# A change to a kernel

A Trainium2 kernel in Tile for eight cores. Each change is traced through the code before it is run; then its result is given, and at the end why.

## The inputs

From the reference program:

~~~python
D_MODEL = 1024
BATCH = 1
SEQ = 1024
DEPTH = 1
MEM_LEN = 256
N_MLSTM_HEADS = 4
MLSTM_HEAD_DIM = 128
MLSTM_WIDTH = N_MLSTM_HEADS * MLSTM_HEAD_DIM
CONV_WIDTH = 4
MLSTM_CHUNK = 128
N_DIFF_HEADS = 4
DIFF_QK_DIM = 64
DIFF_V_DIM = 2 * DIFF_QK_DIM
DIFF_WIDTH = N_DIFF_HEADS * DIFF_V_DIM
Q_BLOCK = 128
N_MEM_HEADS = 4
MEM_HEAD_DIM = 128
MEM_WIDTH = N_MEM_HEADS * MEM_HEAD_DIM
MIX_WIDTH = MLSTM_WIDTH + DIFF_WIDTH + MEM_WIDTH
IN_WIDTHS = (MLSTM_WIDTH, MLSTM_WIDTH, MLSTM_WIDTH,
             2 * N_DIFF_HEADS * DIFF_QK_DIM, 2 * N_DIFF_HEADS * DIFF_QK_DIM, DIFF_WIDTH, DIFF_WIDTH,
             MEM_WIDTH, MEM_WIDTH)
IN_WIDTH = 4608
NORM_EPS = 1e-6
kernel_name = 'hybrid_mlstm_diffattn_memxattn'
_first_inputs = setup_float32
_narrow_inputs = setup_float32
~~~

The reference program's inputs, by name, type and shape, before any split over the cores:

~~~text
x: bfloat16 [1, 1024, 1024]
mem: bfloat16 [1, 256, 1024]
norm_g: bfloat16 [1, 1024]
w_in: bfloat16 [1, 1024, 4608]
conv_w: bfloat16 [1, 4, 512]
conv_b: bfloat16 [1, 512]
wq_m: bfloat16 [1, 4, 128, 128]
wk_m: bfloat16 [1, 4, 128, 128]
wv_m: bfloat16 [1, 4, 128, 128]
w_if: bfloat16 [1, 1536, 8]
b_if: bfloat16 [1, 8]
mnorm_g: bfloat16 [1, 512]
skip_m: bfloat16 [1, 512]
lam_q1: bfloat16 [1, 64]
lam_k1: bfloat16 [1, 64]
lam_q2: bfloat16 [1, 64]
lam_k2: bfloat16 [1, 64]
dnorm_g: bfloat16 [1, 512]
mem_norm_g: bfloat16 [1, 1024]
w_mem_kv: bfloat16 [1, 1024, 1024]
w_out: bfloat16 [1, 1536, 1024]
final_g: bfloat16 [1024]
~~~

## The kernel

This version passes the check below. Parts that the changes do not touch are left out, as marked.

~~~python
from collections import deque
from concourse import mybir, bass
from concourse.libnrt import PhysicalAddress, get_dma_mask_from_physical, logical_to_physical_core_id
from concourse.masks import make_identity
BF = mybir.dt.bfloat16
F32 = mybir.dt.float32
ALU = mybir.AluOpType
ACTF = mybir.ActivationFunctionType
AX = mybir.AxisListType
ENG = mybir.EngineType
GROUPS = [list(range(8))]
NEG = -1.0e30
EPS = 1e-6
HF = (slice(0, 512), slice(512, 1024))
def input_shard_spec():
    return {"x": (None, ("core_a", "core_b", "hbm"), None)}
def bc(ap, shape):
    return ap.to_broadcast(shape)
class Ctx:
    pass
class Banks:
    def __init__(self, nc, ps, wsb, hT, bufs):
        self.bufs = bufs
        self.nc, self.ps, self.wsb, self.hT, self.q = nc, ps, wsb, hT, deque()
    def bank(self, name, shape=(128, 512), dt=F32):
        return self.ps.tile(list(shape), dt, name=name, tag="b", bufs=self.bufs)
    def add(self, cost, fn):
        self.q.append((cost, fn))
    def fill(self, t):
        while self.q and t > 0:
            cost, fn = self.q.popleft()
            fn()
            t -= cost
    def projB(self, i, evac, name):
        for hf in range(2):
            box = []
            def step(k, hf=hf, box=box):
                if k == 0:
                    box.append(self.bank("%s%d" % (name, hf)))
                self.nc.tensor.matmul(box[0][:], self.wsb[:, i, k], self.hT[:, k, HF[hf]], start=(k == 0), stop=(k == 7))
            for k in range(8):
                self.add(0.263, lambda k=k, step=step: step(k))
            self.add(0, lambda hf=hf, box=box: evac(hf, box[0]))
    def projA(self, i, evac, name):
        for g in range(2):
            box = []
            def step(c, k, g=g, box=box):
                if not box:
                    box.append(self.bank("%s%d" % (name, g), (128, 4, 128)))
                t0 = (4 * g + c) * 128
                self.nc.tensor.matmul(box[0][:, c], self.hT[:, k, t0:t0 + 128], self.wsb[:, i, k],
                                      start=(k == 0), stop=(k == 7))
            for c in range(4):
                for k in range(8):
                    self.add(0.066, lambda c=c, k=k, step=step: step(c, k))
            self.add(0, lambda g=g, box=box: evac(g, box[0]))
    def silu2(self, i, th, z, name):
        def evac(h, p):
            self.nc.scalar.activation(out=th[:, HF[h]], in_=p[:], func=ACTF.Tanh, scale=0.5)
            self.nc.vector.scalar_tensor_tensor(out=z[:, HF[h]], in0=th[:, HF[h]], scalar=1.0, in1=p[:],
                                                op0=ALU.add, op1=ALU.mult)
        self.projB(i, evac, name)
def out_x(nc, g):
    g.po = [g.B.bank("po%d" % hf) for hf in range(2)]
    for hf in range(2):
        nc.tensor.matmul(g.po[hf][:], g.ident[:], g.xs[:, HF[hf]], start=True, stop=False)
def out_mm(nc, g, src, r0, w0):
    for r in range(4):
        for hf in range(2):
# ... lines 70 to 78 stand in the diff
    nc.vector.tensor_scalar(ss2[:, 2:3], ss2[:, 0:1], 1.0 / 1024, EPS, ALU.mult, ALU.add)
    nc.scalar.activation(out=junk[:, HF[1]], in_=po[1][:], func=ACTF.Square, accum_out=ss2[:, 1:2])
    nc.scalar.activation(out=ss2[:, 3:4], in_=ss2[:, 1:2], func=ACTF.Sqrt, scale=1.0 / 1024, bias=ss2[:, 2:3])
    nc.vector.tensor_tensor(out=pf[:, HF[1]], in0=po[1][:], in1=fgb[:, HF[1]], op=ALU.mult)
    nc.vector.reciprocal(ss2[:, 4:5], ss2[:, 3:4])
    nc.scalar.activation(out=yo[:, HF[0]], in_=pf[:, HF[0]], func=ACTF.Copy, scale=ss2[:, 4:5])
    nc.vector.tensor_scalar(yo[:, HF[1]], pf[:, HF[1]], ss2[:, 4:5], None, ALU.mult)
def first_proj(nc, g, hook):
    cc, hT4, p0 = g.cc, g.hT4, g.p0
    for c in range(4):
        cc.wait_inc(cc.sems[c], g.inc, acquire=[hT4[:, 2 * c:2 * c + 2]])
    xp = [g.B.bank("p0_ps%d" % hf) for hf in range(2)]
    for k, hf in [(k, hf) for k in range(6) for hf in range(2)] + [(6, 0), (7, 0), (6, 1), (7, 1)]:
        if k == 6 and hf == 0:
            hook()
        nc.tensor.matmul(xp[hf][:], g.wsb[:, 0, k], g.hT[:, k, HF[hf]], start=(k == 0), stop=(k == 7))
    nc.scalar.copy(p0[:, 4:516], xp[0][:])
    nc.scalar.copy(p0[:, 516:1028], xp[1][:])
def mem_setup(nc, g):
    mss, mem, mn, memT, gT_, prmT, B, junk, ident = g.mss, g.mem, g.mn, g.memT, g.gT_, g.prmT, g.B, g.junk, g.ident
    for a in range(2):
        nc.scalar.activation(out=junk[:], in_=mem[:, a], func=ACTF.Square, accum_out=mss[:, a:a + 1])
    nc.vector.memset(g.wg[:], 0.0)
    nc.vector.memset(g.p0[:, 0:4], 0.0)
    nc.vector.tensor_scalar(g.brow[:], bc(g.identf[0:8, 7:8], [8, 512]), 0.5, None, ALU.mult)
    nc.vector.tensor_scalar(mss[:, 0:2], mss[:, 0:2], 1.0 / 1024, EPS, ALU.mult, ALU.add)
    nc.scalar.activation(out=mss[:, 2:4], in_=mss[:, 0:2], func=ACTF.Sqrt)
    nc.scalar.activation(out=g.warm[:, 0:1], in_=g.warm[:, 1:2], func=ACTF.Tanh)
# ... lines 107 to 116 left out
    nc.tensor.transpose(pt_ps[:], g.prm[:], ident[0:8, 0:8])
    nc.scalar.copy(prmT[:], pt_ps[:])
    for j in range(4):
        nc.vector.tensor_scalar(g.diagw[:, j], ident[:], prmT[:, j:j + 1], 0.5, ALU.mult, ALU.mult)
    nc.vector.tensor_scalar(g.mgh[:], prmT[:, 4:6], 0.5, None, ALU.mult)
    for a in range(2):
        nc.vector.tensor_tensor(out=memT[:, :, a * 128:(a + 1) * 128], in0=mps[a][:],
                                in1=bc(gT_[:, 8:16].unsqueeze(2), [128, 8, 128]), op=ALU.mult)
    g.warm_pe(2, B.bank("wpm"))
def kernel(tc, ins, outs):
# ... lines 127 to 133 left out
    with tc.sbuf_pool(name="pool", bufs=1) as pool:
        def sb(shape, dt, name):
            return pool.tile(shape, dt, name=name)
# ... lines 137 to 141 left out
        nc.scalar.dma_start(out=prg[0:8, :], in_=ins["norm_g"][0].rearrange("(k p) -> k p", p=128))
        nc.scalar.dma_start(out=prg[8:16, :], in_=ins["mem_norm_g"][0].rearrange("(k p) -> k p", p=128))
        prm = sb([8, 128], BF, "prm")
        nc.vector.memset(prm[:], 0.0)
# ... lines 146 to 158 stand in the diff
        load_w(0)
        load_w(1)
        wm = sb([128, 3, 128], BF, "wm")
        wif = sb([128, 3, 8], BF, "wif")
        warm = sb([128, 2], F32, "warm")
        nc.vector.memset(warm[:], 1.0)
        nc.scalar.activation(out=warm[:, 0:1], in_=warm[:, 1:2], func=ACTF.Sqrt)
        ident = sb([128, 128], BF, "ident")
        make_identity(nc, ident[:])
        identf = sb([128, 128], F32, "identf")
        nc.gpsimd.tensor_copy(identf[:], ident[:])
        nc.gpsimd.dma_start(out=prm[0:4, :], in_=ins["conv_w"][0][:, bass.ds(hcol, 128)])
        for r, n in ((4, "mnorm_g"), (5, "skip_m"), (6, "dnorm_g"), (7, "conv_b")):
            nc.gpsimd.dma_start(out=prm[r:r + 1, :], in_=ins[n][:, bass.ds(hcol, 128)])
        maskT = sb([128, 128], BF, "maskT")
        nc.vector.memset(maskT[:], 0.0)
        nc.gpsimd.affine_select(out=maskT[:], in_=maskT[:], compare_op=ALU.is_ge, fill=NEG, base=0,
# ... lines 176 to 181 left out
        hT = sb([128, 8, 1024], BF, "hT")
        hT4 = hT[:].rearrange("p k (r t) -> p k r t", t=128)
        prmT = sb([128, 8], F32, "prmT_sb")
        mss = sb([128, 6], F32, "mss")
        memT = sb([128, 8, 256], BF, "memT")
        mn = [sb([128, 1024], BF, "mn%d" % a) for a in range(2)]
        wT = sb([128, 3, 128], BF, "wT")
        wg = sb([128, 2, 16], BF, "wg")
        diagw = sb([128, 4, 128], BF, "diagw")
        brow = sb([8, 512], BF, "brow")
        mgh = sb([128, 2], F32, "mgh")
        p0 = sb([128, 1028], BF, "p0")
        recv = sb([128, 8, 16], F32, "recv")
        ycall = sb([128, 8, 128], BF, "ycall")
        half = (slice(0, 64), slice(64, 128))
        w_out_sb = sb([128, 12, 1024], BF, "w_out_sb")
        fgb = sb([128, 1024], BF, "fgb")
# ... lines 199 to 209 stand in the diff
                nc.scalar.activation(out=junk[:, 0:512], in_=xs[:, 0:512], func=ACTF.Square, accum_out=ssa[:, 0:1])
                nc.vector.scalar_tensor_tensor(out=junk[:, 512:], in0=xs[:, 512:], scalar=1.0, in1=xs[:, 512:],
                                               op0=ALU.mult, op1=ALU.mult, accum_out=ssa[:, 1:2])
                nc.vector.tensor_scalar(ssa[:, 1:2], ssa[:, 1:2], 1.0 / 1024, EPS, ALU.mult, ALU.add)
                nc.scalar.activation(out=ssa[:, 2:3], in_=ssa[:, 0:1], func=ACTF.Sqrt, scale=1.0 / 1024, bias=ssa[:, 1:2])
                nc.vector.reciprocal(ssa[:, 3:4], ssa[:, 2:3])
                wps = B.bank("wps")
                def warm_pe(n, wps):
                    for _ in range(n):
                        nc.tensor.matmul(wps[:], ident[:], xs[:, 0:512], start=True, stop=True)
                for hf in range(2):
                    nc.vector.tensor_scalar(xn[:, HF[hf]], xs[:, HF[hf]], ssa[:, 3:4], None, ALU.mult)
                warm_pe(3, wps)
                pg_ps = B.bank("pg_ps", (128, 16), BF)
                nc.tensor.transpose(pg_ps[:], prg[:], ident[0:16, 0:16])
                nc.scalar.copy(gT_[:], pg_ps[:])
                xT = []
                for c in range(4):
                    p = B.bank("xT%d" % c, (128, 2, 128), BF)
                    for k in range(2):
                        nc.tensor.transpose(p[:, k], xn[:, (2 * c + k) * 128:(2 * c + k + 1) * 128], ident[:])
                    xT.append(p)
                warm_pe(5, wps)
                if True:
                    for c in range(4):
                        sl = slice(2 * c, 2 * c + 2)
                        nc.vector.tensor_tensor(out=mine[:, sl], in0=xT[c][:],
                                                in1=bc(gT_[:, sl].unsqueeze(2), [128, 2, 128]), op=ALU.mult)
                        inc = cc.remote_dma_broadcast_einops(hT4[:, sl], mine[:, sl], remote_sem=cc.sems[c],
                                                             repeat="R p k f -> S p k R f")
                    trig0 = cc.triggers[0]
            def after_bcast(dma):
                tc.add_manual_dep(dma.ins, trig0.ins.name, SYNC_DEP, reason="queue behind gather")
                return dma
            def load_tail(trig):
                ds = [nc.sync.dma_start(out=w_out_sb[:, 4 * i:4 * i + 4], in_=rows(ins["w_out"][0][i * 512:(i + 1) * 512, :], 4))
                      for i in (2, 0, 1)]
                ds.append(nc.sync.dma_start(out=fgb[:], in_=ins["final_g"][:].unsqueeze(0).to_broadcast([128, 1024])))
                for d in ds:
                    tc.add_manual_dep(d.ins, trig.ins.name, SYNC_DEP, reason="queue order")
            for n, v in list(locals().items()):
                setattr(g, n, v)
            def send_y(r):
                cc.remote_dma_broadcast_einops(yall[:], yT[:], remote_sem=cc.sems[r + 4], rearrange="R f S t -> S f R t")
            def mul_yc():
# ... lines 255 to 262 stand in the diff
                    g.B = Banks(nc, g.ps, wsb, hT, 8)
                    mlstm_arm(tc, nc, ins, g, ap)
            with cmp.Else():
                with tc.sbuf_pool(name="dpool", bufs=1) as ap, tc.psum_pool(name="dps", bufs=1) as g.ps:
                    g.B = Banks(nc, g.ps, wsb, hT, 4)
                    diff_arm(tc, nc, ins, g, ap)
            if True:
                for arm in tc.SwitchCoreId([ENG.Pool], n=128):
# ... lines 271 to 274 left out
                    if rank != 0:
                        cc.remote_dma(yy[:, rank], yo[:], remote_sem=cc.sems[7 + rank], pid=pa.pnc, routing_id=pa.rid,
                                      dma_engine_mask=get_dma_mask_from_physical(arm.pa.phys, d))
                    else:
                        cc.wait_entry_barrier(synchronizes=[yy[:]])
                        for r in range(1, 8):
                            n = bin(get_dma_mask_from_physical(phys(r), d)).count("1")
                            cc.wait_inc(cc.sems[7 + r], n, acquire=[yy[:, r]])
        with tc.If(pid == 0):
            nc.scalar.dma_start(out=out[0, 0:128, :], in_=yo[:])
            for r in (1, 2, 3, 4, 5, 6, 7):
                eng = nc.sync if r % 2 else nc.scalar
                eng.dma_start(out=out[0, r * 128:(r + 1) * 128, :], in_=yy[:, r])
def mlstm_arm(tc, nc, ins, g, pool):
    cc = g.cc
    sb = lambda shape, dt, name: pool.tile(shape, dt, name=name)
    ident, identf, maskT, wm, wg, memT, mgh = g.ident, g.identf, g.maskT, g.wm, g.wg, g.memT, g.mgh
    recv, yT, ycall, hT, xm = g.recv, g.yT, g.ycall, g.hT, g.p0
    SC = 128.0 ** -0.5
    B = g.B
    bank, add, fill, mm = B.bank, B.add, B.fill, nc.tensor.matmul
    bsel = sb([128, 8], BF, "bsel")
    nc.sync.dma_start(out=bsel[:], in_=ins["b_if"][:, :].to_broadcast([128, 8]))
    for j, n in enumerate(("wq_m", "wk_m", "wv_m")):
        g.after_bcast(nc.sync.dma_start(out=wm[:, j], in_=ins[n][0][bass.ds(g.head, 1), :, :].rearrange("o d e -> d (o e)")))
    g.after_bcast(nc.sync.dma_start(out=g.wif[:], in_=ins["w_if"][0].rearrange("(j c) g -> c j g", c=512)[bass.ds(g.hcol, 128)]))
    g.after_bcast(g.load_w(3))
# ... lines 302 to 308 stand in the diff
    nc.gpsimd.memset(onesf[:], 1.0)
    zf = sb([128, 128], F32, "zf")
    nc.gpsimd.memset(zf[:], 0.0)
    tri = sb([128, 128], F32, "tri")
    nc.gpsimd.affine_select(out=tri[:], in_=onesf[:], compare_op=ALU.is_ge, fill=0.0, base=0,
                            pattern=[[1, 128]], channel_multiplier=-1)
    selc = sb([40, 8, 128], BF, "selc")
    nM2 = sb([40, 128], BF, "nM2")
    nc.gpsimd.memset(selc[:], 0.0)
    nc.gpsimd.memset(nM2[:], 0.0)
    for r0 in (0, 32):
        nc.gpsimd.tensor_copy(selc[r0:r0 + 8], bc(identf[r0:r0 + 8, r0:r0 + 8].unsqueeze(2), [8, 8, 128]))
# ... lines 321 to 323 left out
    xcv = sb([128, 1024], BF, "xcv")
    thc = sb([128, 1024], BF, "thc")
    gsb = sb([128, 8, 16], F32, "gsb")
    kn = sb([128, 8, 128], BF, "kn")
    va = sb([128, 8, 129], BF, "va")
# ... lines 329 to 338 stand in the diff
    vm = sb([128, 2, 129], BF, "vm")
    nc.gpsimd.memset(vm[:, :, 128:129], 1.0)
    mxn = sb([128, 8], F32, "mxn")
    dgm = sb([128, 8, 128], BF, "dgm")
    pT = sb([128, 2, 1024], BF, "pT")
    ocn = sb([128, 8, 128], BF, "ocn")
    rdc = sb([128, 8], F32, "rdc")
    ycT = sb([128, 8, 128], BF, "ycT")
    warm2 = sb([128, 1], F32, "warm2")
    def q_rows(lhs, rhs, evac, name):
        for h in range(2):
            def go(h=h):
                p = bank("%s%d" % (name, h), (128, 4, 128))
                for c in range(4):
                    mm(p[:, c], lhs(4 * h + c), rhs(4 * h + c), start=True, stop=True)
                evac(h, p)
            add(0.27, go)
    def q_cols(w, src, evac, name):
        for hf in range(2):
            def go(hf=hf):
                p = bank("%s%d" % (name, hf))
                mm(p[:], w, src[:, HF[hf]], start=True, stop=True)
                evac(hf, p)
            add(0.263, go)
    def act_copy(dst, scale=1.0):
        return lambda h, p: nc.scalar.activation(out=dst(h), in_=p[:], func=ACTF.Copy, scale=scale)
    def dve_copy(dst, scale=1.0):
        return lambda h, p: nc.vector.tensor_scalar(dst(h), p[:], scale, None, ALU.mult)
# ... lines 367 to 372 stand in the diff
            cv.append(p)
# ... lines 374 to 438 stand in the diff
        gts = sb([128, 16], F32, "gts")
        R_ = sb([128, 9], F32, "R_")
        nc.vector.memset(R_[:, 0:1], 0.0)
        nc.vector.memset(P_[:, 0:1], 0.0)
        nc.vector.tensor_reduce(out=gts[:], in_=recv[:, 0:4].rearrange("p r f -> p f r"), axis=AX.X, op=ALU.add)
        gt2 = gts[:].rearrange("p (c a) -> p c a", a=2)
        f_ap, i_ap = gt2[:, :, 1], gt2[:, :, 0]
# ... lines 446 to 479 stand in the diff
        nc.vector.tensor_copy(cmx[:], bc(Lm[:, 127:128], [8, 128]))
        fill(0.8)
# ... lines 482 to 494 stand in the diff
        nc.vector.tensor_copy(nM2[0:8, :], nM[:])
        nc.vector.tensor_tensor(out=nM2[32:40, :], in0=nM[:], in1=nM2[0:8, :], op=ALU.subtract)
        E = sb([128, 4, 8], F32, "E")
        Ee = sb([128, 4, 8], F32, "Ee")
        nc.vector.tensor_tensor(out=E[:, 0], in0=u, in1=R_[:, 1:9], op=ALU.subtract)
        nc.vector.tensor_tensor(out=E[:, 1], in0=R_[:, 0:8], in1=R_[:, 1:9], op=ALU.subtract)
# ... lines 501 to 520 stand in the diff
            p = bank("sc_ps%d" % h, (128, 4, 128))
            for c in range(4):
# ... lines 523 to 534 stand in the diff
                nc.vector.tensor_copy(Cf[:, 0], k)
            else:
                nc.vector.scalar_tensor_tensor(out=Cf[:, c], in0=Cf[:, c - 1], scalar=dec[:, c:c + 1], in1=k,
                                               op0=ALU.mult, op1=ALU.add)
            nc.gpsimd.tensor_copy(Cb[:, c], Cf[:, c])
        def w_go(h):
            nc.vector.tensor_tensor(out=W[:, 4 * h:4 * h + 4], in0=scp[h][:], in1=D[:, 4 * h:4 * h + 4], op=ALU.mult)
        def mst_go(a, hf):
            st = bank("mst%d_%d" % (a, hf))
            mm(st[:], kmT[:, a * 128:(a + 1) * 128], qcT[:, HF[hf]], start=True, stop=False)
            mm(st[:], ones_bf[:], dgm[:].rearrange("p c t -> p (c t)")[:, HF[hf]], start=False, stop=True)
            nc.scalar.activation(out=pT[:, a, HF[hf]], in_=st[:], func=ACTF.Exp)
        def av_go(c0):
            cs = range(c0, min(c0 + 3, 8))
            n = len(cs)
            p = bank("oc%d" % c0, (128, 3, 129))
            for c in cs:
                for a in range(2):
# ... lines 553 to 614 stand in the diff
        nc.vector.tensor_scalar(hs[:, 2], hs[:, 0], 1.0 / 128, None, ALU.mult)
        nc.vector.scalar_tensor_tensor(out=hs[:, 3], in0=hs[:, 2], scalar=-1.0, in1=hs[:, 2], op0=ALU.mult, op1=ALU.mult)
        nc.vector.scalar_tensor_tensor(out=hs[:, 3], in0=hs[:, 1], scalar=1.0 / 128, in1=hs[:, 3], op0=ALU.mult, op1=ALU.add)
        nc.vector.tensor_tensor(out=rd[:, 2], in0=s_, in1=s_, op=ALU.mult)
        nc.vector.scalar_tensor_tensor(out=rd[:, 2], in0=rd[:, 2], scalar=0.25, in1=hs[:, 3], op0=ALU.mult, op1=ALU.mult)
        nc.vector.tensor_scalar(rd[:, 2], rd[:, 2], 0.0, EPS, ALU.max, ALU.add)
        nc.scalar.activation(out=rd[:, 3], in_=rd[:, 2], func=ACTF.Sqrt)
# ... lines 622 to 630 stand in the diff
            nc.vector.tensor_scalar(yn[:, c], ht[:, c], hs[:, 2, c:c + 1], rd[:, 5, c:c + 1], ALU.subtract, ALU.mult)
            nc.scalar.activation(out=yn[:, 4 + c], in_=ht[:, 4 + c], func=ACTF.Identity, scale=rd[:, 5, 4 + c:5 + c],
# ... lines 633 to 645 stand in the diff
def diff_arm(tc, nc, ins, g, pool):
    cc = g.cc
    sb = lambda shape, dt, name: pool.tile(shape, dt, name=name)
    ident, p0, yT, ycall, half = g.ident, g.p0, g.yT, g.ycall, g.half
    B = g.B
    bank, add, fill, mm = B.bank, B.add, B.fill, nc.tensor.matmul
    lv = sb([128, 4, 64], BF, "lv")
    for j, n in enumerate(("lam_q1", "lam_k1", "lam_q2", "lam_k2")):
# ... lines 654 to 659 stand in the diff
    lm = sb([128, 4], F32, "lm")
    dg = sb([128, 1], F32, "dg")
    mask = sb([128, 128], BF, "mask")
    nc.gpsimd.memset(mask[:], 0.0)
    nc.gpsimd.affine_select(out=mask[:], in_=mask[:], compare_op=ALU.is_ge, fill=NEG, base=0,
# ... lines 665 to 667 left out
    va = sb([128, 8, 128], BF, "vda")
    kT = sb([128, 1024], BF, "kTd")
    on = sb([128, 8, 128], BF, "on")
    nmx = sb([128, 8, 2], F32, "nmx")
    ls = sb([128, 8, 2], F32, "ls")
    rl = sb([128, 8, 2], F32, "rl")
# ... lines 674 to 680 stand in the diff
        nc.scalar.activation(out=P[j][:, m, 0:n], in_=src, func=ACTF.Exp, bias=nmx[:, j, m:m + 1], accum_out=ls[:, j, m:m + 1])
    def S(j):
        t = slice(4 + j * 128, 4 + (j + 1) * 128)
        n = (j + 1) * 128
        P[j] = pool.tile([128, 2, 1024], BF, name="P%d" % j, tag="P", bufs=3)
        tile_ = None
        for m in range(2):
# ... lines 688 to 693 left out
            for g0 in range(0, n, 512):
                g1 = min(g0 + 512, n)
                mm(dst[:, g0:g1], p0[h, t], kT[h, g0:g1], start=True, stop=(g1 < n))
            mm(dst[:, n - 128:n], ident[:], mask[:], start=False, stop=True)
            if j >= 4:
                nc.vector.tensor_reduce(out=nmx[:, j, m:m + 1], in_=dst[:, 0:n], axis=AX.X, op=ALU.max, negate=True)
                exp_go(j, m, dst[:, 0:n], n)
        if j < 4:
            nc.vector.tensor_reduce(out=nmx[:, j], in_=tile_[:, :, 0:n], axis=AX.X, op=ALU.max, negate=True)
            for m in range(2):
                exp_go(j, m, tile_[:, m, 0:n], n)
    def C(j):
# ... lines 706 to 708 left out
        nc.gpsimd.tensor_scalar(dcs[j][:], ident[:], cf[:, j:j + 1], 1.0, ALU.mult, ALU.mult)
# ... lines 710 to 732 left out
    def Y2(j0, j1):
        op = bank("op%d" % j0, (128, 4, 128), BF)
        for j in range(j0, j1):
            nc.tensor.transpose(op[:, j - j0], on[:, j], ident[:])
        nc.vector.scalar_tensor_tensor(out=yT[:, j0:j1], in0=op[:, 0:j1 - j0], scalar=dg[:],
                                       in1=zd[:, j0 * 128:j1 * 128].rearrange("p (c t) -> p c t", t=128),
                                       op0=ALU.mult, op1=ALU.mult)
    def send_zc():
        cc.remote_dma_broadcast_einops(ycall[:], zc[:].rearrange("p (c t) -> p c t", t=128), remote_sem=cc.sems[5],
                                       rearrange="R f S t -> S f R t")
    with tc.manual_schedule(engines={ENG.PE, ENG.Activation, ENG.DVE, ENG.Pool}):
        nc.scalar.activation(out=g.warm[:, 0:1], in_=g.warm[:, 1:2], func=ACTF.Tanh)
        pt_ps = bank("prmT", (128, 8), BF)
        nc.tensor.transpose(pt_ps[:], g.prm[:], ident[0:8, 0:8])
        nc.scalar.copy(g.prmT[:], pt_ps[:])
        cc.wait_inc(cc.sems[4], 8, acquire=[g.recv[:]])
        first_proj(nc, g, lambda: None)
        def k_ev(h, p):
            if h:
                nc.vector.tensor_scalar(kT[:, HF[h]], p[:], 0.125, None, ALU.mult)
            else:
                nc.scalar.activation(out=kT[:, HF[h]], in_=p[:], func=ACTF.Copy, scale=0.125)
        B.projB(1, k_ev, "k_ps")
        fill(100)
        for j in range(2):
            nc.vector.tensor_tensor(out=lp[:, j], in0=lv[:, 2 * j], in1=lv[:, 2 * j + 1], op=ALU.mult)
        nc.vector.tensor_reduce(out=lm[:, 0:2], in_=lp[:], axis=AX.X, op=ALU.add)
        nc.scalar.activation(out=lm[:, 0:2], in_=lm[:, 0:2], func=ACTF.Exp)
        nc.vector.tensor_scalar(lm[:, 2:3], lm[:, 1:2], lm[:, 0:1], -0.2, ALU.subtract, ALU.add)
        nc.vector.tensor_scalar(dg[:], g.prmT[:, 6:7], 0.5 * 0.8, None, ALU.mult)
# ... lines 763 to 770 stand in the diff
            if 0 <= j - 1 < 8:
                C(j - 1)
            fill(FA[j])
            if 0 <= j - 2 < 8:
                T(j - 2)
            fill(FA[j])
            if 0 <= j - 3 < 8:
                A(j - 3)
            if j == 8:
                fill(100)
# ... lines 781 to 784 left out
            elif j > 8:
# ... lines 786 to 788 left out
        nc.scalar.activation(out=dj[:, 0:1], in_=lm[:, 0:1], func=ACTF.Sqrt)
        out_x(nc, g)
        g.mul_yc()
        out_mm(nc, g, g.yc, 0, 8)
        g.wait_y()
        out_mm(nc, g, g.yall, 4, 4)
        out_final(nc, g)
~~~

## The check

Each version is built for the chip and then run in the instruction-level simulator with its race detector on. The run must end, and the outputs must be finite and agree with the reference within bounds. A version can fail by a data race, a semaphore race, a deadlock, NaN or inf, wrong values, a read of memory that it has not written, or a refusal by the build. The simulator fills memory that was never written with NaN and refuses most reads of bytes that still belong to an earlier tile. Tile gives a tile its slot at its first write; tiles of one tag take their slots in the order in which the code first writes them, while other ready work may be reordered; a deadlock over slots is found when the kernel is built. The race detector takes semaphore waits and drains, with what follows from them, as order. Queue order serves between TensorE's matmuls and transposes, except in the row-tile case below; on another engine it does not order a compute instruction's write after an earlier compute instruction's read, whatever the distance. It also counts as data races, when nothing orders them, two engines on one PSUM bank and 32-partition quadrant, reads included; two matmuls from different row tiles of one tiling mode into one bank and quadrant; and two Pool instructions in which different Q7 cores both read or both write the same 16 partitions, the cores being counted from each operand's start partition. A wait on an engine's compute instruction covers its earlier compute instructions. Most reads of SBUF or PSUM bytes last written under another tensor's name are refused, padding included.

## Change 1, to the kernel above

~~~diff
--- before.py
+++ after.py
@@ -70,9 +70,10 @@
             nc.tensor.matmul(g.po[hf][:], src[:, r0 + r], g.w_out_sb[:, w0 + r, HF[hf]], start=False, stop=False)
 def out_final(nc, g):
     po, fgb, junk, yo = g.po, g.fgb, g.junk, g.yo
+    nc.vector.tensor_tensor(out=g.ym[:], in0=g.yall[:, 0:4], in1=g.zall[:, 4:8], op=ALU.mult)
     for hf in range(2):
         for r in range(4):
-            nc.tensor.matmul(po[hf][:], g.yall[:, r], g.w_out_sb[:, r, HF[hf]], start=False, stop=(r == 3))
+            nc.tensor.matmul(po[hf][:], g.ym[:, r], g.w_out_sb[:, r, HF[hf]], start=False, stop=(r == 3))
     ss2, pf = g.ss2, g.pf
     nc.scalar.activation(out=junk[:, HF[0]], in_=po[0][:], func=ACTF.Square, accum_out=ss2[:, 0:1])
     nc.vector.tensor_tensor(out=pf[:, HF[0]], in0=po[0][:], in1=fgb[:, HF[0]], op=ALU.mult)
@@ -146,13 +147,15 @@
         role = pid // 4
         head = pid % 4
         hcol = head * 128
-        wsb = sb([128, 5, 8, 128], BF, "wsb")
+        wsb = sb([128, 6, 8, 128], BF, "wsb")
         w_in = ins["w_in"][0]
         def load_w(i):
             if i == 3:
                 off = hcol + (1 - role) * 512 + 3072
             elif i == 4:
                 off = hcol + 4096
+            elif i == 5:
+                off = hcol + 1024
             else:
                 off = hcol + role * 1536 + 512 * i
             return nc.sync.dma_start(out=wsb[:, i], in_=rows(w_in[:, bass.ds(off, 128)], 8))
@@ -199,11 +202,13 @@
         yT = sb([128, 8, 128], BF, "yT")
         yall = sb([128, 8, 128], BF, "yall")
         yc = sb([128, 4, 128], BF, "yc")
+        zall = sb([128, 8, 128], BF, "zall")
+        ym = sb([128, 4, 128], BF, "ym")
         yo = sb([128, 1024], BF, "yo")
         ss2 = sb([128, 6], F32, "ss2")
         pf = sb([128, 1024], F32, "pf")
         yy = sb([128, 8, 1024], BF, "yy")
-        with tc.collective(replica_groups=GROUPS, shared_outs=[hT[:], recv[:], ycall[:], yall[:], yy[:]], sems=15) as cc:
+        with tc.collective(replica_groups=GROUPS, shared_outs=[hT[:], recv[:], ycall[:], yall[:], zall[:], yy[:]], sems=16) as cc:
             g.cc = cc
             with tc.psum_pool(name="ps", bufs=1) as ps, tc.manual_schedule(engines={ENG.PE, ENG.Activation, ENG.DVE}):
                 B = Banks(nc, ps, wsb, hT, 6)
@@ -255,8 +260,13 @@
                 cc.wait_inc(cc.sems[5], 16, acquire=[ycall[:]])
                 nc.gpsimd.tensor_tensor(out=yc[:], in0=ycall[:, 0:4], in1=ycall[:, 4:8], op=ALU.mult)
             def wait_y():
+                cc.wait_inc(cc.sems[15], 8, acquire=[zall[:, 4:8]])
                 cc.wait_inc(cc.sems[6], 8, acquire=[yall[:, 4:8]])
                 cc.wait_inc(cc.sems[7], 8, acquire=[yall[:, 0:4]])
+            def send_z(z):
+                cc.remote_dma_broadcast_einops(zall[:], z[:].rearrange("p (c t) -> p c t", t=128), remote_sem=cc.sems[15],
+                                               rearrange="R f S t -> S f R t")
+            g.send_z = send_z
             g.send_y, g.wait_y, g.mul_yc = send_y, wait_y, mul_yc
             with tc.If(pid < 4) as cmp:
                 with tc.sbuf_pool(name="mpool", bufs=1) as ap, tc.psum_pool(name="mps", bufs=1) as g.ps:
@@ -302,7 +312,6 @@
     wkv = sb([128, 2, 8, 128], BF, "wkv")
     for j in range(2):
         g.after_bcast(nc.sync.dma_start(out=wkv[:, j], in_=g.rows(ins["w_mem_kv"][0][:, bass.ds(g.hcol + 512 * j, 128)], 8)))
-    g.after_bcast(g.load_w(2))
     ones_bf = sb([128, 128], BF, "ones_bf")
     nc.gpsimd.memset(ones_bf[:], 1.0)
     onesf = sb([128, 128], F32, "onesf")
@@ -329,10 +338,7 @@
     nc.gpsimd.memset(va[:, :, 128:129], 1.0)
     qT = sb([128, 1024], BF, "qT")
     kT = sb([128, 1024], BF, "kT")
-    scb = sb([128, 8, 128], BF, "scb")
     tho = sb([128, 8, 128], BF, "tho")
-    thz = sb([128, 1024], BF, "thz")
-    zm = sb([128, 1024], BF, "zm")
     sx = sb([128, 1024], BF, "sx")
     qcT = sb([128, 1024], BF, "qcT")
     kmT = sb([128, 256], BF, "kmT")
@@ -367,6 +373,7 @@
     with tc.manual_schedule(engines={ENG.PE, ENG.Activation, ENG.DVE, ENG.Pool}):
         mem_setup(nc, g)
         first_proj(nc, g, lambda: None)
+        wT_ps = bank("wT_ps", (128, 3, 128), BF)
         cv = []
         for hf in range(2):
             p = bank("cv%d" % hf)
@@ -374,65 +381,59 @@
             mm(p[:], g.prm[:], g.brow[:], start=True, stop=False)
             for j in range(4):
                 mm(p[:], g.diagw[:, j], xm[:, 1 + j + hf * 512:1 + j + hf * 512 + 512], start=False, stop=(j == 3))
-        wT_ps = bank("wT_ps", (128, 3, 128), BF)
-        for j in range(3):
-            nc.tensor.transpose(wT_ps[:, j], wm[:, j], ident[:])
-        nc.vector.tensor_copy(g.wT[:], wT_ps[:])
+            if hf == 0:
+                for j in range(3):
+                    nc.tensor.transpose(wT_ps[:, j], wm[:, j], ident[:])
+                nc.vector.tensor_copy(g.wT[:], wT_ps[:])
+        B.projA(1, lambda h, p: nc.scalar.activation(out=tho[:, 4 * h:4 * h + 4], in_=p[:], func=ACTF.Tanh, scale=0.5), "om_ps")
+        wg_ps = bank("wg_ps", (128, 2, 8))
+        mm(wg_ps[:, 0], g.wT[:, 0], g.wif[:, 0], start=True, stop=False)
+        mm(wg_ps[:, 0], g.wT[:, 1], g.wif[:, 1], start=False, stop=True)
+        mm(wg_ps[:, 1], g.wT[:, 2], g.wif[:, 2], start=True, stop=True)
         for hf in range(2):
             nc.scalar.activation(out=thc[:, HF[hf]], in_=cv[hf][:], func=ACTF.Tanh)
             nc.vector.scalar_tensor_tensor(out=xcv[:, HF[hf]], in0=thc[:, HF[hf]], scalar=1.0, in1=cv[hf][:],
                                            op0=ALU.add, op1=ALU.mult)
-        B.projA(1, lambda h, p: nc.scalar.activation(out=tho[:, 4 * h:4 * h + 4], in_=p[:], func=ACTF.Tanh, scale=0.5), "om_ps")
-        fill(0.4)
-        wg_ps = bank("wg_ps", (128, 2, 8))
-        mm(wg_ps[:, 0], g.wT[:, 0], g.wif[:, 0], start=True, stop=False)
-        mm(wg_ps[:, 0], g.wT[:, 1], g.wif[:, 1], start=False, stop=True)
-        mm(wg_ps[:, 1], g.wT[:, 2], g.wif[:, 2], start=True, stop=True)
-        nc.scalar.copy(wg[:, :, 0:8].rearrange("p j (s a) -> p j a s", a=2), wg_ps[:].rearrange("p j (a s) -> p j a s", a=2))
-        om_rest = list(B.q)
-        B.q.clear()
-        B.projB(3, act_copy(lambda h: qcT[:, HF[h]], SC), "qc_ps")
-        fill(1.0)
+            if hf == 0:
+                nc.scalar.copy(wg[:, :, 0:8].rearrange("p j (s a) -> p j a s", a=2), wg_ps[:].rearrange("p j (a s) -> p j a s", a=2))
+        fill(0.5)
         gp = bank("gp", (128, 8, 16))
         for c in range(8):
+            if c == 4:
+                fill(0.3)
             mm(gp[:, c], xm[:, 4 + c * 128:132 + c * 128], wg[:, 1], start=True, stop=False)
-            fill(0.05 if c == 3 else 0)
             mm(gp[:, c], xcv[:, c * 128:(c + 1) * 128], wg[:, 0], start=False, stop=True)
         nc.vector.tensor_tensor(out=gsb[:].rearrange("p s (c a) -> p c s a", a=2), in0=gp[:].rearrange("p c (s a) -> p c s a", a=2),
                                 in1=bc(bsend[:].unsqueeze(1), [128, 8, 8, 2]), op=ALU.add)
         cc.remote_dma_broadcast_einops(recv[:], gsb[:], remote_sem=cc.sems[4], rearrange="R p S f -> S p R f")
         g.load_tail(cc.triggers[-1])
-        qc_rest = list(B.q)
+        om_rest = list(B.q)
         B.q.clear()
-        def km_go():
-            p = bank("km_ps", (128, 256))
-            for k in range(8):
-                mm(p[:], wkv[:, 0, k], memT[:, k], start=(k == 0), stop=(k == 7))
-            nc.scalar.copy(kmT[:], p[:])
+        q_rows(lambda c: xm[:, 4 + c * 128:132 + c * 128], lambda c: wm[:, 2], dve_copy(lambda h: va[:, 4 * h:4 * h + 4, 0:128]), "v_ps")
+        q_rows(lambda c: xcv[:, c * 128:(c + 1) * 128], lambda c: wm[:, 1], act_copy(lambda h: kn[:, 4 * h:4 * h + 4], SC), "k_ps")
+        q_cols(wm[:, 0], xcv, act_copy(lambda h: qT[:, HF[h]]), "q_ps")
+        q_cols(wm[:, 1], xcv, dve_copy(lambda h: kT[:, HF[h]], SC), "kT_ps")
+        fill(100)
+        km_ps = bank("km_ps", (128, 256))
+        for k in range(8):
+            mm(km_ps[:], wkv[:, 0, k], memT[:, k], start=(k == 0), stop=(k == 7))
+        B.projB(3, act_copy(lambda h: qcT[:, HF[h]], SC), "qc_ps")
+        B.q.extend(om_rest)
         def vm_go(a):
             p = bank("vm_ps%d" % a, (128, 128))
             for k in range(8):
                 mm(p[:], memT[:, k, a * 128:(a + 1) * 128], wkv[:, 1, k], start=(k == 0), stop=(k == 7))
             nc.scalar.copy(vm[:, a, 0:128], p[:])
-        def ms_go(i):
-            p = bank("ms_ps%d" % i, (128, 2, 256))
+        msp = {}
+        def ms_mm(i):
+            p = msp[i] = bank("ms_ps%d" % i, (128, 2, 256))
             for c in range(2):
                 t0 = (i * 2 + c) * 128
                 mm(p[:, c], qcT[:, t0:t0 + 128], kmT[:], start=True, stop=True)
-            nc.vector.tensor_reduce(out=mxn[:, i * 2:i * 2 + 2], in_=p[:], axis=AX.X, op=ALU.max, negate=True)
+        def ms_red(i):
+            nc.vector.tensor_reduce(out=mxn[:, i * 2:i * 2 + 2], in_=msp[i][:], axis=AX.X, op=ALU.max, negate=True)
             for c in range(2):
                 nc.gpsimd.tensor_scalar(dgm[:, 2 * i + c], ident[:], mxn[:, 2 * i + c:2 * i + c + 1], 1.0, ALU.mult, ALU.mult)
-        def zm_ev(h, p):
-            nc.scalar.activation(out=thz[:, HF[h]], in_=p[:], func=ACTF.Tanh, scale=0.5)
-            nc.vector.scalar_tensor_tensor(out=zm[:, HF[h]], in0=thz[:, HF[h]], scalar=1.0, in1=p[:], op0=ALU.add, op1=ALU.mult)
-        q_rows(lambda c: xm[:, 4 + c * 128:132 + c * 128], lambda c: wm[:, 2], dve_copy(lambda h: va[:, 4 * h:4 * h + 4, 0:128]), "v_ps")
-        q_rows(lambda c: xcv[:, c * 128:(c + 1) * 128], lambda c: wm[:, 1], act_copy(lambda h: kn[:, 4 * h:4 * h + 4], SC), "k_ps")
-        n1 = 0
-        while qc_rest[n1][0]:
-            n1 += 1
-        B.q.extend(qc_rest[:n1 + 1])
-        add(1.1, km_go)
-        fill(100)
         cc.wait_inc(cc.sems[4], 8, acquire=[recv[:]])
         gw = sb([128, 10, 8], F32, "gw")
         fa, fe, fl_, lf, P_, F_, u = (gw[:, i] for i in range(7))
@@ -446,34 +447,20 @@
         nc.vector.scalar_tensor_tensor(out=fa, in0=f_ap, scalar=-1.0, in1=f_ap, op0=ALU.mult, op1=ALU.max)
         nc.scalar.activation(out=fe, in_=fa, func=ACTF.Exp, scale=-1.0)
         nc.scalar.activation(out=fl_, in_=fe, func=ACTF.Ln, bias=1.0)
-        nc.scalar.activation(out=warm2[:], in_=fe[:, 0:1], func=ACTF.Exp)
-        ms_go(0)
-        ms_go(1)
-        kTp = [None, None]
-        q_cols(wm[:, 0], xcv, act_copy(lambda h: qT[:, HF[h]]), "q_ps")
-        q_cols(wm[:, 1], xcv, lambda h, p: kTp.__setitem__(h, p), "kT_ps")
-        fill(100)
-        def kT_ev(h):
-            nc.vector.tensor_scalar(kT[:, HF[h]], kTp[h][:], SC, None, ALU.mult)
-        B.q.extend(qc_rest[n1 + 1:])
-        B.projB(2, zm_ev, "zm_ps")
-        for a in range(2):
-            add(0.53, lambda a=a: vm_go(a))
-        B.q.extend(om_rest)
-        fill(1.3)
+        nc.vector.tensor_copy(kmT[:], km_ps[:])
+        fill(2.1)
         nc.vector.scalar_tensor_tensor(out=lf, in0=f_ap, scalar=0.0, in1=fl_, op0=ALU.min, op1=ALU.subtract)
         nc.vector.tensor_tensor_scan(out=P_[:, 1:8], data0=onesf[:, 0:7], data1=lf[:, 0:7], initial=0.0,
                                      op0=ALU.mult, op1=ALU.add)
         F_ps = bank("F_ps", (128, 8))[:]
         mm(F_ps, tri[:], lf, start=True, stop=False)
         mm(F_ps, onesf[:], P_, start=False, stop=True)
-        kT_ev(0)
+        nc.scalar.activation(out=warm2[:], in_=fe[:, 0:1], func=ACTF.Exp)
         nc.vector.tensor_tensor(out=u, in0=i_ap, in1=F_ps, op=ALU.subtract)
         nc.vector.tensor_copy(F_, F_ps)
-        fill(0.8)
+        fill(0.5)
         uT_ps = bank("uT_ps", (8, 128))
         nc.tensor.transpose(uT_ps[:], u, identf[:])
-        kT_ev(1)
         Lm = sb([8, 128], F32, "Lm")
         nc.vector.tensor_tensor_scan(out=Lm[:], data0=zf[0:8, :], data1=uT_ps[:], initial=0.0, op0=ALU.max, op1=ALU.max)
         cmx = sb([8, 128], F32, "cmx")
@@ -482,13 +469,12 @@
         cm_ps = bank("cm_ps", (128, 8))
         mm(cm_ps[:], cmx[:], identf[0:8, 0:8], start=True, stop=True)
         nc.vector.tensor_tensor_scan(out=R_[:, 1:9], data0=zf[:, 0:8], data1=cm_ps[:], initial=0.0, op0=ALU.max, op1=ALU.max)
-        fill(0.35)
+        mbs = [bank("mb%d" % h, (128, 4, 128)) for h in range(2)]
+        mm(mbs[0][:], ident[:], bc(maskT[:].unsqueeze(1), [128, 4, 128]), start=True, stop=False)
         rc_ps = bank("rc_ps", (8, 1))
         mm(rc_ps[:], R_[0:1, 0:8], onesf[0:1, 0:1], start=True, stop=True)
         nM = sb([8, 128], F32, "nM")
-        mbs = [bank("mb%d" % h, (128, 4, 128)) for h in range(2)]
-        for h in range(2):
-            mm(mbs[h][:], ident[:], bc(maskT[:].unsqueeze(1), [128, 4, 128]), start=True, stop=False)
+        mm(mbs[1][:], ident[:], bc(maskT[:].unsqueeze(1), [128, 4, 128]), start=True, stop=False)
         rc_sb = sb([8, 1], F32, "rc_sb")
         nc.vector.tensor_copy(rc_sb[:], rc_ps[:])
         nc.vector.tensor_scalar(nM[:], Lm[:], rc_sb[:], -1.0, ALU.max, ALU.mult)
@@ -501,20 +487,21 @@
         D = sb([128, 8, 128], BF, "D")
         W = sb([128, 8, 128], BF, "W")
         vw = sb([128, 8, 129], BF, "vw")
+        Gb = sb([128, 7, 128], BF, "Gb")
+        qs = sb([128, 7, 128], BF, "qs")
+        fill(0.6)
         nMt_ps = bank("nMt_ps", (128, 8))
         nc.tensor.transpose(nMt_ps[:], nM[:], identf[0:8, 0:8])
         for c in range(8):
             mm(mbs[c // 4][:, c % 4], selc[:, c], nM2[:], start=False, stop=(c % 4 == 3))
-        nc.vector.tensor_tensor(out=E[:, 2], in0=nMt_ps[:], in1=R_[:, 0:8], op=ALU.add)
         nc.vector.tensor_tensor(out=E[:, 3], in0=nMt_ps[:], in1=F_, op=ALU.subtract)
-        wR, dec, gT, floor = (Ee[:, i] for i in range(4))
-        nc.scalar.activation(out=Ee[:], in_=E[:], func=ACTF.Exp)
+        wR, dec, floor = Ee[:, 0], Ee[:, 1], Ee[:, 3]
+        nc.scalar.activation(out=Ee[:, 0:2], in_=E[:, 0:2], func=ACTF.Exp)
         for c in range(8):
             nc.scalar.activation(out=D[:, c], in_=mbs[c // 4][:, c % 4], func=ACTF.Exp, bias=u[:, c:c + 1])
-        ms_go(2)
-        for c in range(4):
+        for c in range(3):
             nc.vector.tensor_scalar(vw[:, c], va[:, c], wR[:, c:c + 1], None, ALU.mult)
-        for c in range(4, 7):
+        for c in range(3, 7):
             nc.gpsimd.tensor_scalar(vw[:, c], va[:, c], wR[:, c:c + 1], 1.0, ALU.mult, ALU.mult)
         scp = []
         for h in range(2):
@@ -523,12 +510,14 @@
                 t = slice((4 * h + c) * 128, (4 * h + c + 1) * 128)
                 mm(p[:, c], kT[:, t], qT[:, t], start=True, stop=True)
             scp.append(p)
+        ms_mm(0)
         Cf = sb([128, 7, 129], F32, "Cf")
         Cb = sb([128, 7, 129], BF, "Cb")
-        kvp = [bank("kvp%d" % i, (128, 3, 129)) for i in range(3)]
-        def kv(lo, hi):
-            for c in range(lo, hi):
-                mm(kvp[c // 3][:, c % 3], kn[:, c], vw[:, c], start=True, stop=True)
+        kvp = [None] * 3
+        def kv(i):
+            kvp[i] = bank("kvp%d" % i, (128, 3, 129))
+            for c in range(3 * i, min(3 * i + 3, 7)):
+                mm(kvp[i][:, c % 3], kn[:, c], vw[:, c], start=True, stop=True)
         def cf(c):
             k = kvp[c // 3][:, c % 3]
             if c == 0:
@@ -553,62 +542,59 @@
                     mm(p[:, c - c0], pT[:, a, c * 128:(c + 1) * 128], vm[:, a], start=(a == 0), stop=(a == 1))
             nc.vector.reciprocal(rdc[:, c0:c0 + n], p[:, 0:n, 128])
             for c in cs:
-                nc.scalar.activation(out=ocn[:, c], in_=p[:, c - c0, 0:128], func=ACTF.Copy, scale=rdc[:, c:c + 1])
+                nc.gpsimd.tensor_scalar(ocn[:, c], p[:, c - c0, 0:128], rdc[:, c:c + 1], 0.5, ALU.mult, ALU.mult)
         def oct_go():
             p = bank("ocT", (128, 8, 128), BF)
             for c in range(8):
                 nc.tensor.transpose(p[:, c], ocn[:, c], ident[:])
-            nc.scalar.activation(out=ycT[:], in_=p[:], func=ACTF.Copy, scale=0.5)
+            nc.gpsimd.tensor_copy(ycT[:], p[:])
             cc.remote_dma_broadcast_einops(ycall[:], ycT[:], remote_sem=cc.sems[5], rearrange="R f S t -> S f R t")
-        kv(0, 3)
-        ms_go(3)
-        fill(0.5)
+        fill(0.3)
+        kv(0)
+        ms_red(0)
         for c in range(3):
             cf(c)
+        gb = [bank("gb%d" % h, (128, 4, 128)) for h in range(2)]
+        for c in range(1, 8):
+            mm(gb[c // 4][:, c % 4], selc[:, c], nM2[:], start=True, stop=True)
+            nc.scalar.activation(out=Gb[:, c - 1], in_=gb[c // 4][:, c % 4], func=ACTF.Exp, bias=R_[:, c:c + 1])
+        nc.scalar.activation(out=Ee[:, 3], in_=E[:, 3], func=ACTF.Exp)
+        kv(1)
+        kv(2)
         w_go(0)
-        fill(0.5)
-        kv(3, 7)
         for c in range(3, 7):
             cf(c)
         w_go(1)
-        rest = list(B.q)
-        B.q.clear()
-        for hf in range(2):
-            for a in range(2):
-                add(0.53, lambda a=a, hf=hf: mst_go(a, hf))
-        B.q.extend(rest)
         fill(100)
-        for c0 in (0, 3, 6):
-            add(0.4, lambda c0=c0: av_go(c0))
-        add(0.6, oct_go)
-        nc.gpsimd.tensor_scalar(sx[:], xcv[:], mgh[:, 1:2], 1.0, ALU.mult, ALU.mult)
-        nd = sb([128, 8, 129], F32, "nd")
+        nc.vector.tensor_tensor(out=qs[:], in0=qT[:].rearrange("p (c t) -> p c t", t=128)[:, 1:8], in1=Gb[:], op=ALU.mult)
+        for i in range(1, 4):
+            ms_mm(i)
+            ms_red(i)
         ht = sb([128, 8, 128], F32, "ht")
         hs = sb([128, 4, 8], F32, "hs")
         hj = sb([128, 128], F32, "hj")
+        rd = sb([128, 6, 8], F32, "rd")
+        dn = sb([128, 8], F32, "dn")
         for c0 in (0, 3, 6):
             cs = range(c0, min(c0 + 3, 8))
             n = len(cs)
             np_ = bank("np%d" % c0, (128, 3, 129))
-            ip_ = bank("ip%d" % c0, (128, 3, 129))
             for c in cs:
-                mm(np_[:, c - c0], W[:, c], va[:, c], start=True, stop=True)
+                mm(np_[:, c - c0], W[:, c], va[:, c], start=True, stop=(c == 0))
+                if c:
+                    mm(np_[:, c - c0], qs[:, c - 1], Cb[:, c - 1], start=False, stop=True)
             for c in cs:
-                if c:
-                    mm(ip_[:, c - c0], qT[:, c * 128:(c + 1) * 128], Cb[:, c - 1], start=True, stop=True)
-            nc.scalar.copy(nd[:, c0:c0 + n], np_[:, 0:n])
-            fill(1.2)
-            for c in cs:
-                if c:
-                    nc.vector.scalar_tensor_tensor(out=nd[:, c], in0=ip_[:, c - c0], scalar=gT[:, c:c + 1], in1=nd[:, c],
-                                                   op0=ALU.mult, op1=ALU.add)
-                nc.vector.scalar_tensor_tensor(out=ht[:, c], in0=tho[:, c], scalar=1.0, in1=nd[:, c, 0:128],
+                nc.vector.scalar_tensor_tensor(out=ht[:, c], in0=tho[:, c], scalar=1.0, in1=np_[:, c - c0, 0:128],
                                                op0=ALU.add, op1=ALU.mult, accum_out=hs[:, 0, c:c + 1])
                 nc.scalar.activation(out=hj[:], in_=ht[:, c], func=ACTF.Square, accum_out=hs[:, 1, c:c + 1])
-        fill(100)
+            nc.vector.tensor_copy(dn[:, c0:c0 + n], np_[:, 0:n, 128])
+            mst_go(*((0, 0), None, None, (1, 0), None, None, (0, 1))[c0])
+        mst_go(1, 1)
+        nc.gpsimd.tensor_scalar(sx[:], xcv[:], mgh[:, 1:2], 1.0, ALU.mult, ALU.mult)
+        for a in range(2):
+            vm_go(a)
         nc.scalar.activation(out=warm2[:], in_=g.mss[:, 0:1], func=ACTF.Sqrt)
-        rd = sb([128, 6, 8], F32, "rd")
-        nc.vector.scalar_tensor_tensor(out=rd[:, 0], in0=nd[:, :, 128], scalar=-1.0, in1=nd[:, :, 128], op0=ALU.mult, op1=ALU.max)
+        nc.vector.scalar_tensor_tensor(out=rd[:, 0], in0=dn[:], scalar=-1.0, in1=dn[:], op0=ALU.mult, op1=ALU.max)
         nc.vector.tensor_tensor(out=rd[:, 0], in0=rd[:, 0], in1=floor, op=ALU.max)
         nc.vector.reciprocal(rd[:, 1], rd[:, 0])
         s_ = rd[:, 1]
@@ -622,9 +608,9 @@
         nc.vector.reciprocal(rd[:, 4], rd[:, 3])
         nc.vector.scalar_tensor_tensor(out=rd[:, 5], in0=rd[:, 4], scalar=0.5, in1=s_, op0=ALU.mult, op1=ALU.mult)
         nc.vector.scalar_tensor_tensor(out=hs[:, 3], in0=hs[:, 2], scalar=-1.0, in1=rd[:, 5], op0=ALU.mult, op1=ALU.mult)
-        out_x(nc, g)
-        g.mul_yc()
-        out_mm(nc, g, g.yc, 0, 8)
+        for c0 in (0, 3, 6):
+            av_go(c0)
+        oct_go()
         yn = sb([128, 8, 128], BF, "yn")
         yp = [bank("yp%d" % h, (128, 4, 128), BF) for h in range(2)]
         for c in range(4):
@@ -633,13 +619,13 @@
                                  bias=hs[:, 3, 4 + c:5 + c])
         for c in range(8):
             nc.tensor.transpose(yp[c // 4][:, c % 4], yn[:, c], ident[:])
-        t1 = sb([128, 1024], BF, "t1")
-        yTf = yT[:].rearrange("p c t -> p (c t)")
         for hf in range(2):
-            nc.vector.scalar_tensor_tensor(out=t1[:, HF[hf]], in0=yp[hf][:].rearrange("p c t -> p (c t)"), scalar=mgh[:, 0:1],
-                                           in1=sx[:, HF[hf]], op0=ALU.mult, op1=ALU.add)
-            nc.vector.tensor_tensor(out=yTf[:, HF[hf]], in0=t1[:, HF[hf]], in1=zm[:, HF[hf]], op=ALU.mult)
+            nc.vector.scalar_tensor_tensor(out=yT[:, 4 * hf:4 * hf + 4], in0=yp[hf][:], scalar=mgh[:, 0:1],
+                                           in1=sx[:, HF[hf]].rearrange("p (c t) -> p c t", t=128), op0=ALU.mult, op1=ALU.add)
         g.send_y(3)
+        out_x(nc, g)
+        g.mul_yc()
+        out_mm(nc, g, g.yc, 0, 8)
         g.wait_y()
         out_mm(nc, g, g.yall, 4, 4)
         out_final(nc, g)
@@ -654,6 +640,7 @@
         nc.sync.dma_start(out=lv[:, j], in_=ins[n][:, :].to_broadcast([128, 64]))
     g.after_bcast(g.load_w(2))
     g.after_bcast(g.load_w(4))
+    g.after_bcast(g.load_w(5))
     g.after_bcast(g.load_w(3))
     g.load_tail(g.trig0)
     lp = sb([128, 2, 64], F32, "lp")
@@ -674,7 +661,7 @@
     cf = sb([128, 8], F32, "cf")
     oss = sb([128, 4, 8], F32, "oss")
     dj = sb([128, 128], F32, "dj")
-    thz, zd, thc, zc = (sb([128, 1024], BF, n) for n in ("thz", "zd", "thc", "zc"))
+    thz, zd, thc, zc, thm, zmd = (sb([128, 1024], BF, n) for n in ("thz", "zd", "thc", "zc", "thm", "zmd"))
     nlam = lm[:, 2:3]
     P, dcs, pdTs, os_, ops = {}, {}, {}, {}, {}
     def exp_go(j, m, src, n):
@@ -763,8 +750,10 @@
         B.projA(2, lambda h, p: nc.scalar.copy(va[:, 4 * h:4 * h + 4, 0:128], p[:]), "v_ps")
         B.silu2(4, thc, zc, "zc_ps")
         add(0, send_zc)
+        B.silu2(5, thm, zmd, "zm_ps")
+        add(0, lambda: g.send_z(zmd))
         B.silu2(3, thz, zd, "zd_ps")
-        FA = (1.5, 1.5, 1.5, 0.7, 0.7, 0.7, 0.5, 0.5, 0.5, 0, 0, 0, 0)
+        FA = (1.5, 1.5, 1.5, 1.1, 1.1, 1.1, 0.8, 0.8, 0.5, 0, 0, 0, 0)
         for j in range(12):
             if j < 8:
                 S(j)
~~~

### Trace

1. The hunks, in order.
 - `out_final`: new DVE product `g.ym = g.yall[:, 0:4] * g.zall[:, 4:8]`; the matmuls read `g.ym`.
 - `wsb` grows from 5 to 6 slabs; `load_w(5)` uses `hcol + 1024`.
 - New `zall` and `ym`; `shared_outs` gains `zall`; `sems` goes from 15 to 16.
 - `wait_y` waits on `sems[15]`; `send_z` is added.
 - mlstm arm: `load_w(2)`, `scb`, `thz` and `zm` go.
 - mlstm arm: `wT_ps`, tho, wg, gp, v/k/q/kT, km, qc and ms are reordered over tag `b` (8 banks).
 - mlstm arm: the inter-chunk term moves into PSUM through `gb`, `Gb` and `qs`; `nd` and `ip_` go and `dn` comes.
 - mlstm arm: `av_go` and `oct_go` move their evacuations from ScalarE to `nc.gpsimd`; the order of av, send_y and out_x changes.
 - diff arm: `load_w(5)`, `thm`, `zmd`, `silu2(5)`, `send_z`, new `FA` fills.

2. The gate operand. Does diff compute the z that mlstm used to compute? The old offset for i=2 with role 0 was `hcol + role * 1536 + 512 * i` = hcol + 1024, and the new branch gives hcol + 1024. Slab 5 is inside the six slabs. `silu2` forms (tanh(z/2)+1)*z, the same expression as the removed `zm_ev`. `mgh` and the 0.5 factors stay on the y side, so yT times z is formed in `ym` exactly as before, apart from rounding. The algebra agrees.

3. The semaphores. Could `sems[15]` collide? Final rows use `cc.sems[7 + rank]`, ranks 1 to 7, so 8 to 14. `sems[4]` is recv, 5 ycall, 6 and 7 yall, 0 to 3 hT. Index 15 is the new sixteenth semaphore and has one use.
 The count: ycall waits 16 with eight senders, so 2 per sender; zall has the four diff cores as senders, hence 8, the number in `wait_inc(cc.sems[15], 8, acquire=[zall[:, 4:8]])`. The rows 4 to 7 are those of diff ranks, and `ym` reads only those rows of zall. Both arms call `wait_y` before `out_final`, so the DVE read follows the acquire.

4. Early mlstm order. Is `wT` ready for `wg_ps`? The three transposes and `nc.vector.tensor_copy(g.wT[:], wT_ps[:])` stand inside the hf==0 trip, before the wg matmuls. `wg` is written by `nc.scalar.copy` in the hf==0 trip, before the gp loop. Although `wT_ps` is named first, it takes its slot at its first transpose, after cv0. This closes.

5. Fills around qc and om. The first queue is om. `fill(0.5)` runs 8 steps of 0.066 (0.528), and `fill(0.3)` runs 5 more, so om0 stands partly filled at 13 steps and goes into `om_rest`. v, k, q and kT then drain by `fill(100)`.
 `fill(2.1)` runs eight qc steps (2.104) and stops before the evacuation. `fill(0.5)` evacuates qc0 and starts qc1. Therefore `ms_mm(0)`, which reads `qcT[:, 0:256]` and `kmT`, follows both writers. `fill(100)` before `ms_mm(1)` finishes qc1, both om banks and tho.

6. Slots. Does the peak pass 8? Around `kv(2)` the live tiles are om0, qc1, sc0, sc1, gb0, gb1, kvp1 and kvp2, with ms0 and kvp0 on their way out. That is eight. ms0 is freed by `ms_red(0)` and kvp0 by `cf(0..2)`, both earlier on DVE than `w_go(0)`; gb is freed by ACT exps that need only PE work already issued. `w_go(0)` needs sc0 and D, so sc0 is freed without kvp2. No wait cycle shows here.

7. The in-PSUM inter-chunk term. Does `start=True` on a neighbour column erase a partial sum in `np_`? Each c from 1 on runs W with start, then `qs` with `start=False` immediately after it, before the next c; c=0 runs W alone. The later start clears bits but not data, as the PSUM page of the Trainium skill says, and the finished sums stay. In `gb`, column 0 of bank 0 is never written and never read, since the loop starts at c=1. `Gb[:, c-1]` = exp(-M + R_[:, c]), the old E[:, 2] factor for chunk c; `qs[:, c-1]` pairs with qT chunk c and `Cb[:, c-1]`. `E[:, 2]` is now unwritten, and the two Exps cover only 0:2 and 3, so it is not read.

8. The memory attention. `mst_go` runs (0,0) at c0=0, (1,0) at c0=3, (0,1) at c0=6, then (1,1): all four pT quarters. `dgm` for chunks 0 to 7 comes from `ms_red(0..3)` before them. Both `vm_go` calls precede `av_go`, and column 128 of `vm` has its memset. The data dependences close.

9. `av_go`'s evacuation. p is `bank("oc%d" % c0, (128, 3, 129))`, and `Banks.bank` allocates it from `self.ps`, which for this arm is `tc.psum_pool(name="mps", bufs=1) as g.ps`. The new line is
 `nc.gpsimd.tensor_scalar(ocn[:, c], p[:, c - c0, 0:128], rdc[:, c:c + 1], 0.5, ALU.mult, ALU.mult)`.
 Its main input is therefore in PSUM and its engine is GpSimd, named explicitly. Is that legal? The Trainium skill's PSUM page gives GpSimdE neither read nor write there, and says any GpSimd op with a PSUM operand fails the back end's BIR verifier. First trip: c0=0, c=0, `p[:, 0, 0:128]`. Last: c0=6, c=7, `p[:, 1, 0:128]`. All eight are illegal. The explicit engine leaves no choice for Tile to route elsewhere.

10. `oct_go` repeats it: `p = bank("ocT", (128, 8, 128), BF)` is PSUM, and `nc.gpsimd.tensor_copy(ycT[:], p[:])` reads it. Other Pool ops are legal by contrast: `dgm` takes `ident` and `mxn`, `vw` takes `va` and `wR`, `sx` takes `xcv` and `mgh`, and `mul_yc` takes `ycall`; all are SBUF tiles. Scaling is not at fault either: 0.5 merely moved from the copy of ocT to the ocn step.

11. Could the illegal lines be skipped? `for c0 in (0, 3, 6): av_go(c0)` and `oct_go()` are plain Python calls inside `mlstm_arm`, which is traced under `tc.If(pid < 4)` whatever the core. The instructions enter every build.

12. The diff side. `load_w(5)` precedes `silu2(5)`, and `send_z` is queued after both halves of `zmd`; the j == 8 `fill(100)` drains anything left. Growth there is 2 KiB for wsb, 2 for zall, 1 for ym and 4 for thm and zmd, a small amount.

13. Weighing. The gate relocation, the new semaphore, the bank order and the PSUM accumulation hold as traced. The nine GpSimd instructions with a PSUM source are certain on every schedule and are met at the build, before any simulated race or value could appear. The forecast is a refusal by the build.

Verdict before the run: the build refuses it (chance of passing: 3 in 100).

### Result

The version was refused by the build.

~~~text
ValueError: I-779 (InstTensorScalarPtr): ins[0], tensor 'oc0_771', is in PSUM, which the Pool engine (nc.gpsimd) cannot read or write, and the compiler refuses it. Issue this instruction on nc.vector or nc.scalar, or give it a tensor in SBUF
~~~

## Trying a fix

Steps 9 and 10 found it. The message's `oc0_771` is the `bank("oc%d" % c0, ...)` tile, and its InstTensorScalarPtr is the `ocn` scaling on `nc.gpsimd`. The `ycT` copy of `ocT` repeats the slip. Both need `nc.vector`, which reads PSUM and keeps ScalarE relieved.

~~~diff
--- before.py
+++ after.py
@@ -543,10 +543,10 @@
             nc.vector.reciprocal(rdc[:, c0:c0 + n], p[:, 0:n, 128])
             for c in cs:
-                nc.gpsimd.tensor_scalar(ocn[:, c], p[:, c - c0, 0:128], rdc[:, c:c + 1], 0.5, ALU.mult, ALU.mult)
+                nc.vector.tensor_scalar(ocn[:, c], p[:, c - c0, 0:128], rdc[:, c:c + 1], 0.5, ALU.mult, ALU.mult)
         def oct_go():
             p = bank("ocT", (128, 8, 128), BF)
             for c in range(8):
                 nc.tensor.transpose(p[:, c], ocn[:, c], ident[:])
-            nc.gpsimd.tensor_copy(ycT[:], p[:])
+            nc.vector.tensor_copy(ycT[:], p[:])
             cc.remote_dma_broadcast_einops(ycall[:], ycT[:], remote_sem=cc.sems[5], rearrange="R f S t -> S f R t")
         fill(0.3)
~~~

VectorE may read PSUM, and both outputs are bf16 tiles in SBUF, so all nine refused instructions become legal with the same arithmetic. Each `oc` bank is read by code that precedes the next one, so tag `b` gains no wait cycle. The refusal could still hide a fault: the diff arm's four banks now carry a partly filled projection into later trips, SBUF grows there by 9 KiB, and the gate product rounds once more. These risks look small. Chance of passing: 85 in 100.

The patched version passed the check.

The run confirms that moving nine evacuations to VectorE cures the fault and uncovers no second one for the check; the patched version was not run on a chip. It gives up the move of these copies to Pool, whose work VectorE now takes beside its own. Not so: "the gate product rounds once more". Before, `t1` and `yT` were rounded; now `yT` and `ym` are. Not so either: "Both need `nc.vector`". `nc.scalar`, which did both evacuations before the change, may read PSUM too. No other printed Pool line reads PSUM.

## Why change 1 failed

The rule that decides the case is that the Pool engine has no access to PSUM, as both the message and the Trainium skill's PSUM page say. Before the change both evacuations were `nc.scalar.activation`, on an engine that may read PSUM. Because each new line names `nc.gpsimd`, nothing can route it elsewhere.

On a chip. The build refuses this version, so no program exists and nothing reaches a chip.

The trace in hindsight. The forecast was right, by the true cause. Steps 9 and 10 decided it. Recounted, steps 5 and 6 are wrong about qc1. After `fill(2.1)`, `fill(0.5)` runs two of its eight steps, the unchanged `fill(0.8)` four, and `fill(0.6)` the last two, the evacuation and two more steps of om0. So qc1 is finished before `ms_mm(0)` and is not left to `fill(100)`, and the list of live tiles around `kv(2)` in step 6 should have seven entries, without qc1. The true count leaves the slots looser, so the slip does not touch the forecast.

The pass of the patched version, which differs only in those evacuations, settles for the simulator the doubts of steps 3, 5, 6 and 7: the count of 8 on `sems[15]`, the fill order, the slot order over 8 banks and the accumulation in `np_`. The trace named no second fault.

To carry over. When a change moves a PSUM evacuation to another engine, follow the source tile back to its pool before anything else: an operand from a PSUM pool cannot go to `nc.gpsimd`, though `nc.vector` and `nc.scalar` may read it.
